# A change to a kernel

A Trainium2 kernel in Tile. Each change is traced through the code before it is run; then its result is given, and at the end why.

## The inputs

From the reference program:

~~~python
D_MODEL = 2048
BATCH = 1
SEQ = 256
DEPTH = 2
N_MIXERS = 2
N_MLA_LAYERS = (DEPTH + 1) // 2
N_SSM_LAYERS = DEPTH // 2
D_FF = 4 * D_MODEL
RMS_EPS = 1e-6
MLA_HEADS = 16
QK_NOPE_DIM = 128
QK_ROPE_DIM = 64
QK_HEAD_DIM = QK_NOPE_DIM + QK_ROPE_DIM
V_HEAD_DIM = 128
Q_LORA_RANK = 512
KV_LORA_RANK = 512
MLA_IN_DIM = Q_LORA_RANK + KV_LORA_RANK + QK_ROPE_DIM
ROPE_THETA = 10000.0
Q_BLOCK = 128
SSM_EXPAND = 2
SSM_D_INNER = SSM_EXPAND * D_MODEL
SSM_HEAD_DIM = 64
SSM_HEADS = SSM_D_INNER // SSM_HEAD_DIM
SSM_GROUPS = 8
SSM_HEADS_PER_GROUP = SSM_HEADS // SSM_GROUPS
SSM_STATE = 128
SSM_CONV_WIDTH = 4
SSM_CHUNK = 256
SSM_CONV_DIM = SSM_D_INNER + 2 * SSM_GROUPS * SSM_STATE
SSM_IN_DIM = SSM_D_INNER + SSM_CONV_DIM + SSM_HEADS
kernel_name = "hybrid_mla_mamba2_sqrelu_trunk"
~~~

The reference program's inputs, by name, type and shape:

~~~text
x: float32 [1, 256, 2048]
positions: int32 [1, 256]
mix_norm_g: float32 [2, 2048]
mlp_norm_g: float32 [2, 2048]
mlp_w_in: float32 [2, 2048, 8192]
mlp_w_out: float32 [2, 8192, 2048]
mla_w_in: float32 [1, 2048, 1088]
mla_q_norm_g: float32 [1, 512]
mla_w_uq: float32 [1, 512, 3072]
mla_kv_norm_g: float32 [1, 512]
mla_w_ukv: float32 [1, 512, 4096]
mla_qk_norm_q: float32 [1, 192]
mla_qk_norm_k: float32 [1, 192]
mla_w_o: float32 [1, 2048, 2048]
ssm_w_in: float32 [1, 2048, 10304]
ssm_conv_w: float32 [1, 4, 6144]
ssm_conv_b: float32 [1, 6144]
ssm_dt_bias: float32 [1, 64]
ssm_a_log: float32 [1, 64]
ssm_d: float32 [1, 64]
ssm_norm_g: float32 [1, 4096]
ssm_w_out: float32 [1, 4096, 2048]
~~~

## The kernel

This version passes the check below. Parts that the changes do not touch are left out, as marked.

~~~python
import math
from contextlib import ExitStack
import numpy as np
import concourse.bacc as bacc
import concourse.bass as bass
import concourse.tile as tile
from concourse import bass_utils, mybir
F32 = mybir.dt.float32
F32R = mybir.dt.float32r
I32 = mybir.dt.int32
AF = mybir.ActivationFunctionType
ALU = mybir.AluOpType
AX = mybir.AxisListType
PSUM = bass.MemoryType.PSUM
P = 128
S = 256
D = 2048
FF = 8192
EPS = 1e-6
HEADS = 16
UNITS = 8
HD = 192
GROUPS = 8
SCALE = HD ** -0.5
NEG = -1.0e30
LEAST = -3.0e38
MAGIC = 12582912.0
C_ID, C_G0, C_GQ, C_GK, C_MQ, C_TRI, C_SEL = 0, 128, 144, 336, 528, 656, 784
C_INV, C_DTB, C_ALOG, C_CW, C_CB, C_DSK, C_END = 848, 880, 944, 1008, 1200, 1248, 1312
def inv_two_pi_parts():
    from fractions import Fraction
    pi = Fraction(3141592653589793238462643383279502884197169399375105820974944592307816406286, 10 ** 75)
    rest, parts = 1 / (2 * pi), []
    for _ in range(5):
        e = math.floor(math.log2(float(rest)))
        step = Fraction(2) ** (e - 11)
        part = (rest / step).__floor__() * step
        parts.append(float(part))
        rest -= part
    return parts
class Unit:
    def __init__(self, key, nk, n, loads, make):
        self.key, self.nk, self.n, self.loads, self.make = key, nk, n, loads, make
class Load:
    def __init__(self, pool, src):
        self.pool, self.src, self.tile = pool, src, None
class Flow:
    def __init__(self, nc, pools, seq, ahead):
        self.nc, self.pools, self.ahead = nc, pools, ahead
        self.units = [u for entry in seq for u in entry(self)]
        self.loaded, self.done, self.at = 0, 0, 0
        self.split = {}
    def fetch(self, ld, cuts=None, beside=None):
        n = ld.src.shape[-1]
        ld.tile = self.pools[ld.pool].tile([P, 1024], F32, tag=ld.pool, name=f"w{ld.pool}{self.loaded}")
        for o, z in cuts or ((0, n),):
            if cuts:
                beside()
            self.nc.sync.dma_start(ld.tile[:, o:z], ld.src[:, o:z])
    def load(self, upto, cuts=None, beside=None):
        while self.loaded < min(upto, len(self.units)):
            for ld in self.units[self.loaded].loads:
                self.fetch(ld, cuts, beside)
            self.loaded += 1
    def halves(self, raw, n, step=None):
        nc = self.nc
        h = self.pools["wh"].tile([P, 1024], F32R, tag="wh", name=f"wh{self.done}")
        lo = self.pools["wl"].tile([P, 1024], F32R, tag="wl", name=f"wl{self.done}")
        for o in range(0, n, step or n):
            v = slice(o, o + (step or n))
            self.last = nc.scalar.activation(h[:, v], raw[:, v], AF.Copy)
            nc.vector.tensor_tensor(lo[:, v], raw[:, v], h[:, v].bitcast(F32), ALU.subtract)
        return h, lo
    def narrow_halves(self, raw):
        nc = self.nc
        out = []
        for q, p in enumerate(("wh", "wl")):
            t = self.pools[p].tile([P, 1024], F32R, tag=p, name=f"{p}{self.done}")
            v = t.rearrange("p (k r n) -> p k r n", r=2, n=64)
            w = raw.rearrange("p (k n) -> p k n", n=64)[:, 8 * q:8 * q + 8]
            nc.scalar.activation(v[:, :, 0], w, AF.Copy)
            nc.vector.tensor_tensor(v[:, :, 1], w, v[:, :, 0].bitcast(F32), ALU.subtract)
            out.append(t)
        return out
    def convert(self, upto):
        while self.done < min(upto, len(self.units)):
            self.load(self.done + 1)
            self.split[self.done] = self.units[self.done].make()
            self.done += 1
    def next(self, key):
        j, u = self.at, self.units[self.at]
        assert u.key == key, (u.key, key)
        self.load(j + 1 + self.ahead[0])
        self.convert(j + 1 + self.ahead[1])
        self.at += 1
        return u, self.split.pop(j)
    def more(self, key):
        return self.at < len(self.units) and self.units[self.at].key == key
    def piece(self, key):
        while True:
            u, (h, lo) = self.next(key)
            n = u.nk * u.n
            end = not self.more(key)
            yield (u.nk, h[:, :n].rearrange("p (k n) -> p k n", k=u.nk),
                   lo[:, :n].rearrange("p (k n) -> p k n", k=u.nk), end)
            if end:
                return
def classical(key, src, nk=4, n=512):
    def units(flow):
        out = []
        if n == 64:
            ld = Load("raw", src)
            return [Unit(key, nk, n, [ld], lambda: flow.narrow_halves(ld.tile))]
        for k in range(0, nk, 2):
            ld = Load("raw", src[:, k * n:(k + 2) * n])
            first = key == ("ain", "c", 0)
            out.append(Unit(key, 2, n, [ld], lambda ld=ld, f=first: flow.halves(ld.tile, 2 * n, 512 if f else None)))
        return out
    return units
def part(key, src):
    def units(flow):
        ld = Load("raw", src)
        return [Unit(key, 2, 512, [ld], lambda: flow.halves(ld.tile, 1024))]
    return units
def seven(layer, p, src):
    state = {}
    def quarter(d, i, j):
        return src[2 * i + d // 2, 2 * p + j][:, (d % 2) * 1024:(d % 2) * 1024 + 1024]
    def unit(flow, name, d):
        nc = flow.nc
        st = state.setdefault(d, {})
        add = lambda out, a, b: nc.vector.tensor_tensor(st[out].tile, st[a].tile, st[b].tile, ALU.add)
        halves = lambda q: flow.halves(st[q].tile, 1024)
        def make():
            if name == "N7":
# ... lines 136 to 139 left out
                return out
            if name == "N5" and d not in LATE5:
                add("b12", "b11", "b12")
                return halves("b12")
            if name == "N6":
# ... lines 145 to 147 left out
                return out
            return halves({"M1": "b11", "N4": "b11", "N5": "b12"}.get(name, name))
        def load(k, pool, q):
            st[k] = Load(pool, quarter(d, *q))
            return st[k]
        loads = {"M1": lambda: [load("b11", "rx", (0, 0))],
                 "N7": lambda: [load("b12", B12, (0, 1)), load("b22", "raw", (1, 1))],
                 "M2": lambda: [load("M2", "raw", (1, 0))], "N3": lambda: [load("N3", "raw", (1, 1))]}
        return Unit(("s", layer, p, name, d), 2, 512, loads.get(name, list)(), make)
    return unit
class Trunk:
    def __init__(self, tc, ctx, d, out):
        self.tc, self.nc, self.d, self.out = tc, tc.nc, d, out
        nc = self.nc
        pool = lambda name, bufs, **kw: ctx.enter_context(tc.tile_pool(name=name, bufs=bufs, **kw))
# ... lines 163 to 168 left out
        self.gb = pool("gb", 2)
        self.wp = {"raw": pool("raw", 6), "wh": pool("wh", 4), "wl": pool("wl", 4)}
        self.queue, self.pump = [], None
        self.nsm = 0
        self.uid = 0
    def name(self, s):
        self.uid += 1
        return f"{s}_{self.uid}"
    def banks(self, ctx, *sizes):
        pools = [ctx.enter_context(self.tc.tile_pool(name=name, bufs=n, space=PSUM, reuse_waits="tile"))
                 for name, n in zip(("acc", "sm", "yp"), sizes)]
        self.acc, self.sm, self.yp = pools + pools[-1:] * (3 - len(pools))
    def ps(self, pool, name):
        return pool.tile([P, 512], F32, tag=pool.name, name=self.name(name))
    def later(self, n, fn):
        self.queue.append([n, fn])
    def tick(self):
        ready = []
        for e in self.queue:
            e[0] -= 1
        ready = [e for e in self.queue if e[0] < 0]
        self.queue = [e for e in self.queue if e[0] >= 0]
        for e in ready:
            e[1]()
        if self.pump:
            self.pump()
    def drain(self):
        while self.queue:
            self.tick()
    def stat(self, n):
        return self.st.tile([P, 16], F32, tag="st", name=self.name("st"))[:, :n]
    def scratch(self):
        return self.s2.tile([P, 512], F32, tag="s2", name=self.name("s2"))
    def acc_tile(self):
        return self.ps(self.acc, "acc")
    def bank(self, wide=True):
        if wide == "acc":
            return self.acc_tile()
        self.nsm += 1
        if wide and self.nsm % 2:
            return self.ps(self.yp, "yp")
        return self.ps(self.sm, "sm")
    def ktile(self, pool, dt=F32R):
        return pool.tile([P, 4, 256], dt, tag=pool.name, name=self.name(pool.name))
    def rsqrt(self, ssq, n, width, eps=EPS, scale=None):
        nc = self.nc
        r = self.stat(n)
        if width:
            ssq, v = self.stat(n), ssq
            nc.gpsimd.tensor_scalar(ssq, v, 1.0 / width, eps, ALU.mult, ALU.add)
        nc.gpsimd.tensor_tensor(r, ssq, self.mhalf[:, :n], ALU.pow)
        return r
    def square_sum(self, src, acc, scale=1.0):
        n = src.shape[-1]
        junk = self.scratch()
        self.nc.scalar.activation(junk[:, :n], src, AF.Square, scale=scale, accum_out=acc)
    def split_out(self, h, lo, src):
        self.nc.scalar.activation(h, src, AF.Copy)
        self.nc.vector.tensor_tensor(lo, src, h.bitcast(F32), ALU.subtract)
    def transposes(self, src, h, lo, t, wide=True):
        sl = slice(t * P, (t + 1) * P)
        self.transposed(src, h[:, :, sl], lo[:, :, sl], wide)
    def transposed(self, src, h, lo, wide=True):
        b = self.bank(wide)
        for j in range(4):
            self.nc.tensor.transpose(b[:, j * P:(j + 1) * P], src[:, j * P:(j + 1) * P], self.ident)
        self.split_out(h, lo, b.rearrange("p (k n) -> p k n", k=4))
    def block(self, keys, lhs, n=512, accs=None, first=True, last=True, mid=()):
        nc = self.nc
        if accs is None:
            accs = [self.acc_tile() for _ in range(2)]
        kt = 0
        for ik, key in enumerate(keys):
            for nk, wh, wl, end in self.flow.piece(key):
                en = last and ik == len(keys) - 1 and end
                for q in range(nk):
                    for t in range(2):
                        ah, al = lhs(kt + q, t)
                        nc.tensor.matmul(accs[t][:, :n], ah, wh[:, q, :], start=first and kt + q == 0, stop=False)
                        nc.tensor.matmul(accs[t][:, :n], al, wh[:, q, :], start=False, stop=False)
                for q in range(nk):
                    for t in range(2):
                        nc.tensor.matmul(accs[t][:, :n], lhs(kt + q, t)[0], wl[:, q, :], start=False, stop=en and q == nk - 1)
                kt += nk
                if not end:
                    for fn in mid:
                        fn()
            self.tick()
        return accs
    def products(self, accs, key, lhs, kt, first, last):
        nc = self.nc
        u, (h, lo) = self.flow.next(key)
        for q in range(2):
            k = 2 * kt + q
            wh, wl = h[:, q * 512:(q + 1) * 512], lo[:, q * 512:(q + 1) * 512]
            for t, b in enumerate(accs):
                ah, al = lhs(k, t)
                nc.tensor.matmul(b, ah, wh, start=first and q == 0, stop=False)
                nc.tensor.matmul(b, ah, wl, start=False, stop=False)
                nc.tensor.matmul(b, al, wh, start=False, stop=last and q == 1)
    def narrow_block(self, key, tiles, then, lag=1):
        nc = self.nc
        w = [t.rearrange("p (k n) -> p k n", n=P) for t in self.flow.next(key)[1]]
        acc = self.bank(False)
        for kt in range(16):
            for i in range(2):
                nc.tensor.matmul(acc[:, :256], w[kt // 8][:, kt % 8], tiles[kt // 4][i][:, kt % 4],
                                 start=kt == 0 and i == 0, stop=kt == 15 and i == 1)
        s = self.scratch()
        nc.vector.tensor_copy(s[:, :256], acc[:, :256])
        def fold():
            b = self.bank(False)
            for t in range(2):
                nc.tensor.matmul(b[:, t * 64:(t + 1) * 64], s[:, t * P:(t + 1) * P], self.cst[:, C_SEL:C_SEL + 64],
                                 start=True, stop=True)
            then(b)
        self.later(lag, fold)
        self.tick()
    def from_tiles(self, tiles, off=0):
        def lhs(kt, t):
            h, lo = tiles[(kt + off) // 4]
            sl = slice(t * P, (t + 1) * P)
            return h[:, (kt + off) % 4, sl], lo[:, (kt + off) % 4, sl]
        return lhs
    def boundary_begin(self, gain, by_tile=False):
        self.nx = {} if by_tile else [None] * 4
        self.by_tile = by_tile
        self.nx_ssq = self.stat(8)
        self.nx_gain = gain
    def gain_tile(self, src):
        t = self.gb.tile([P, 512], F32, tag="gb", name=self.name("gb"))
        self.nc.sync.dma_start(t, src)
        return t
    def finalize(self, nb, accs, wide=True):
        nc = self.nc
        g = self.gain_tile(self.nx_gain[nb])
        if not self.by_tile:
            self.nx[nb] = (self.ktile(self.xtp), self.ktile(self.xtp))
        elif nb % 2 == 0:
            for t in range(2):
                self.nx[nb // 2, t] = [self.ktile(self.xtp).rearrange("p a b -> p (a b)").rearrange("p (k n) -> p k n", n=P)
                                       for _ in range(2)]
        for t in range(2):
            if self.by_tile:
                h, lo = (v[:, 4 * (nb % 2):4 * (nb % 2) + 4] for v in self.nx[nb // 2, t])
            else:
                h, lo = (v[:, :, t * P:(t + 1) * P] for v in self.nx[nb])
            x = self.x[t][nb]
            nc.vector.tensor_tensor(x, accs[t], x, ALU.add)
            xg = self.scratch()
            nc.vector.tensor_tensor(xg, x, g, ALU.mult)
            self.square_sum(x, self.nx_ssq[:, t * 4 + nb:t * 4 + nb + 1])
            self.later(0, lambda h=h, lo=lo, xg=xg: self.transposed(xg, h, lo, wide))
    def boundary_end(self):
        self.xT = self.nx
        self.set_rstd(self.nx_ssq)
    def set_rstd(self, ssq):
        tot = self.stat(2)
        self.nc.vector.tensor_reduce(tot, ssq.rearrange("p (t n) -> p t n", t=2), AX.X, ALU.add)
        r = self.rsqrt(tot, 2, D)
        keep = self.rs_pool[self.phase % 2]
        self.phase += 1
        self.nc.gpsimd.tensor_copy(keep[:, 0:2], r)
        self.nc.gpsimd.tensor_scalar(keep[:, 2:4], r, 0.5, None, ALU.mult)
        self.rs = [keep[:, t:t + 1] for t in range(2)]
        self.rsh = [keep[:, 2 + t:3 + t] for t in range(2)]
    def add_residual(self, nb, accs):
        for t in range(2):
            x = self.x[t][nb]
            self.nc.vector.tensor_tensor(x, accs[t], x, ALU.add)
    def start(self, seq):
        nc, d = self.nc, self.d
        self.flow = Flow(nc, self.wp, seq, (6, 3))
        cst = self.c.tile([P, C_END], F32, name="cst")
        self.cst = cst
        self.ident = cst[:, C_ID:C_ID + P]
        self.mhalf = self.c.tile([P, 16], F32, name="mhalf")
        warm = self.s2.tile([P, 512], F32R, tag="s2", name="warm")
        nc.vector.memset(warm.bitcast(F32), 1.0)
        bank = self.ps(self.sm, "warmed")
        for _ in range(WARM):
            nc.tensor.matmul(bank, warm[:, :P], warm, start=True, stop=True)
        nc.gpsimd.memset(self.mhalf, -0.5)
        nc.scalar.dma_start(cst[:, C_G0:C_GQ], d["cst"][:, C_G0:C_GQ])
        nc.scalar.activation(self.stat(1), self.mhalf[:, :1], AF.Copy)
        raws = [self.ktile(self.k4, F32) for _ in range(4)]
        parts = [(0, slice(k, k + 1)) for k in range(4)] + [(1, slice(0, 2)), (1, slice(2, 4)), (2, slice(0, 4)), (3, slice(0, 4))]
        def some_x():
            j, k = parts.pop(0)
            nc.sync.dma_start(raws[j][:, k], d["xT"][j][:, k])
        self.flow.load(2, ((0, 512), (512, 1024)), some_x)
        for u in range(3, 7):
            some_x()
            self.flow.load(u)
        self.pos = self.c.tile([P, 2], I32, name="pos")
        self.x = [[self.res.tile([P, 512], F32, name=f"x{t}{n}") for n in range(4)] for t in range(2)]
        self.rs_pool = [self.c.tile([P, 4], F32, name=f"rs{i}") for i in range(2)]
        self.phase = 0
        self.xT = [(self.ktile(self.xtp), self.ktile(self.xtp)) for _ in range(4)]
        def split_x(j, ks):
            h, lo = self.xT[j]
            for k in ks:
                g = cst[:, C_G0 + 4 * j + k:C_G0 + 4 * j + k + 1]
                if (j, k) == (0, 0):
                    nc.vector.tensor_scalar(h[:, k], raws[j][:, k], g, None, ALU.mult)
                else:
                    nc.scalar.activation(h[:, k], raws[j][:, k], AF.Copy, scale=g)
                nc.vector.scalar_tensor_tensor(lo[:, k], raws[j][:, k], g, h[:, k].bitcast(F32), ALU.mult, ALU.subtract)
        split_x(0, (0,))
        self.flow.convert(1)
        split_x(0, (1, 2))
        self.flow.convert(2)
        split_x(0, (3,))
        self.flow.load(7)
        nc.sync.dma_start(cst[:, :C_G0], d["cst"][:, :C_G0])
        nc.sync.dma_start(cst[:, C_GQ:], d["cst"][:, C_GQ:])
# ... lines 385 to 389 left out
        def stats(n):
            for t in range(2):
                nc.sync.dma_start(self.x[t][n], d["x"][t * P:(t + 1) * P, n * 512:(n + 1) * 512])
                self.square_sum(self.x[t][n], ssq[:, t * 4 + n:t * 4 + n + 1])
            if n == 3:
                self.set_rstd(ssq)
        for n, at in enumerate(X_AT):
            self.later(at, lambda n=n: stats(n))
    def mlp(self, layer, gain):
        with ExitStack() as ctx:
            self.banks(ctx, 4, 2, 2)
            mp = ctx.enter_context(self.tc.tile_pool(name="mlp", bufs=1, reuse_waits="tile"))
            for name, n in (("rx", 4), ("ry", 1)):
                self.flow.pools[name] = ctx.enter_context(self.tc.tile_pool(name=name, bufs=n, reuse_waits="tile"))
            self.flow.ahead = (4, 3)
            self.mlp_body(mp, layer, gain)
    def combinations(self, mp, xa):
        nc = self.nc
        f, S = {}, {}
        def whole(i, t):
            pool = "rx" if len(f) < 3 else "ry"
            f[i, t] = self.flow.pools[pool].tile([P, 1024], F32, tag=pool, name=self.name("xf"))
            h, lo = (v.rearrange("p k n -> p (k n)").bitcast(F32) for v in xa[i, t])
            nc.vector.tensor_tensor(f[i, t], h, lo, ALU.add)
            return f[i, t]
        def put(name, src, pool):
            S[name] = [(self.ktile(self.xtp).rearrange("p a b -> p (a b)") if pool is None else
                        pool.tile([P, 1024], F32R, name=self.name("s" + name))).rearrange("p (k n) -> p k n", n=P)
                       for _ in range(2)]
            self.split_out(*[v.rearrange("p k n -> p (k n)") for v in S[name]], src)
        def less(out, a, b):
            nc.vector.tensor_tensor(out, a, b, ALU.subtract)
            return out
        def one():
            a21, a11 = whole(0, 1), whole(0, 0)
            a22 = whole(1, 1)
            less(a22, a21, a22)
            put("N5", a22, mp)
            f["s1"] = a22
        def two():
            put("N7", less(f[0, 1], f[0, 1], f[0, 0]), mp)
            put("N6", less(f[0, 0], f[0, 0], f["s1"]), mp)
            a12 = whole(1, 0)
            less(a12, a12, f[0, 0])
        def three():
            put("N3", f[1, 0], None)
        return S, (one, two, three)
    def mlp_body(self, mp, layer, gain):
# ... lines 438 to 440 left out
        def hidden(r, pp, j, t):
            nc.scalar.activation(r, r, AF.Square)
            if (pp, j) not in us:
                us[pp, j] = (self.ktile(self.k4), self.ktile(self.k4))
            h, lo = us[pp, j]
            return lambda wide: self.transposes(r, h, lo, t, wide)
        def relu(src, t):
            r = self.scratch()
            nc.scalar.activation(r, src, AF.Relu, scale=rs[t])
            return r
        def lhs_x(kt, t):
            return [v[:, kt % 8] for v in xa[kt // 8, t]]
        def lhs_u(pp):
            return self.from_tiles([us[pp, 0], us[pp, 1]])
        S, steps = self.combinations(mp, xa)
        S["M1"], S["N4"], S["M2"] = xa[0, 0], xa[1, 1], xa[1, 0]
        out, bank, v, count = {}, {}, {}, {}
        due = []
        at = [0.0, 0.0]
        def when(us, fn):
            due.append((at[0] + us, fn))
        def move(us):
            at[0] += us
            for e in [e for e in due if e[0] <= at[0]]:
                due.remove(e)
                e[1]()
        def turn(r, p, j, t, us):
            fn = hidden(r, p, j, t)
            at[1] = max(at[0] + us, at[1] + TR_GAP)
            due.append((at[1], lambda: fn(False)))
        def pair_of_banks(pool):
            return [pool.tile([P, 512], F32, tag=pool.name, name=self.name(pool.name)) for _ in range(2)]
        sub = lambda o, a, b: nc.vector.tensor_tensor(o, a, b, ALU.subtract)
        plus = lambda o, a, b: nc.vector.tensor_tensor(o, a, b, ALU.add)
        def relu_in_place(r, t):
            nc.scalar.activation(r, r, AF.Relu, scale=rs[t])
            return r
# ... lines 478 to 505 left out
        for tok in tokens:
            key = (tok[0], layer) + tok[1:]
            if tok[0] == "s":
# ... lines 509 to 512 left out
                if count.setdefault(name, 0) % 4 == 0:
                    pool = self.sm if name == "N7" else self.acc
                    bank[name] = pool.tile([P, 512], F32, tag=pool.name, name=self.name("st"))
# ... lines 516 to 559 left out
    def result(self, t, nb, cols, acc):
        x = self.x[t][nb][:, cols]
        self.nc.vector.tensor_tensor(x, acc[:, cols], x, ALU.add)
        self.nc.sync.dma_start(self.out[t * P:(t + 1) * P, nb * 512 + cols.start:nb * 512 + cols.stop], x)
    def last_block(self, keys, lhs):
        units = [(wh, wl) for key in keys for nk, wh, wl, end in self.flow.piece(key)]
        for t, cols in ((0, slice(0, 512)), (1, slice(0, 256)), (1, slice(256, 512))):
            acc = self.acc_tile()
            for i, (wh, wl) in enumerate(units):
                for q in range(2):
                    ah, al = lhs(2 * i + q, t)
                    for a, w in ((ah, wh), (al, wh), (ah, wl)):
                        self.nc.tensor.matmul(acc[:, cols], a, w[:, q, cols], start=i + q == 0 and w is wh and a is ah,
                                              stop=i == len(units) - 1 and q == 1 and w is wl)
            self.result(t, 3, cols, acc)
    def rope_tables(self, mp):
        nc = self.nc
        self.cc = mp.tile([P, 4, 64], F32, name="cc")
        self.ss = mp.tile([P, 4, 64], F32, name="ss")
        posf = self.stat(2)
        nc.vector.tensor_copy(posf, self.pos)
        ang = mp.tile([P, 2, 2, 32], F32, name="ang")
        inv = self.cst[:, C_INV:C_INV + 32]
        raw = mp.tile([P, 2, 32], F32, name="angr")
        for t in range(2):
            nc.vector.tensor_scalar(raw[:, t], inv, posf[:, t:t + 1], None, ALU.mult)
        hi = mp.tile([P, 2, 32], F32R, name="angh")
# ... lines 587 to 590 left out
        tot = mp.tile([P, 128], F32, name="angs")
        pr = mp.tile([P, 128], F32, name="angp")
        rd = mp.tile([P, 128], F32, name="angq")
        def fraction(v, c=MAGIC):
            nc.vector.tensor_scalar(rd, v, c, c, ALU.add, ALU.subtract)
            nc.vector.tensor_tensor(v, v, rd, ALU.subtract)
# ... lines 597 to 631 left out
    def rope(self, mp, x):
        nc = self.nc
        m = x.shape[2]
        cc, ss = (v.rearrange("p (t h) f -> p t h f", t=2)[:, :, 0:m] for v in (self.cc, self.ss))
        a = mp.tile([P, 4, 64], F32, tag="ropea", name=self.name("ra"), bufs=1).rearrange("p (t h) f -> p t h f", t=2)[:, :, 0:m]
        b = mp.tile([P, 4, 64], F32, tag="ropeb", name=self.name("rb"), bufs=1).rearrange("p (t h) f -> p t h f", t=2)[:, :, 0:m]
        nc.gpsimd.tensor_tensor(a, x, cc, ALU.mult)
        nc.gpsimd.tensor_tensor(b[:, :, :, 0:32], x[:, :, :, 32:64], ss[:, :, :, 0:32], ALU.mult)
        nc.gpsimd.tensor_tensor(b[:, :, :, 32:64], x[:, :, :, 0:32], ss[:, :, :, 32:64], ALU.mult)
        nc.gpsimd.tensor_tensor(x, a, b, ALU.add)
# ... lines 642 to 656 left out
    def mla(self, gain):
        nc, d = self.nc, self.d
        with ExitStack() as ctx:
            mp = ctx.enter_context(self.tc.tile_pool(name="mla", bufs=1, reuse_waits="tile"))
            self.mla_body(mp, gain)
    def mla_body(self, mp, gain):
        nc, d = self.nc, self.d
        cq = [mp.tile([P, 4, 256], F32R, name=f"cq{i}") for i in range(2)]
        ckv = [mp.tile([P, 4, 256], F32R, name=f"ckv{i}") for i in range(2)]
        mask = mp.tile([P, 384], F32, name="mask")
        def setup():
            nc.gpsimd.memset(mask[:, P:256], 0.0)
            for o in (0, 256):
                nc.scalar.activation(mask[:, o:o + P], self.cst[:, C_MQ:C_MQ + P], AF.Copy)
            self.rope_tables(mp)
        self.later(2, setup)
        xT = self.from_tiles(self.xT)
        accs = self.block([("ain", "c", q) for q in range(4)], xT)
        for fn in self.latent(accs, d["kvg"], ckv):
            self.later(3, fn)
        accs = self.block([("ain", "q", q) for q in range(4)], xT)
        lat = self.latent(accs, d["qg"], cq)
        kro = mp.tile([P, 2, 64], F32, name="kro")
        krss = mp.tile([P, 4], F32, name="krss")
        kraw = mp.tile([P, 2, 64], F32, name="kraw")
        def k_rope(b):
            for t in range(2):
                nc.vector.tensor_scalar(kraw[:, t], b[:, t * 64:(t + 1) * 64], self.rs[t], None, ALU.mult)
                for h in range(2):
                    self.square_sum(kraw[:, t], krss[:, 2 * t + h:2 * t + h + 1], scale=HD ** -0.5)
                nc.vector.tensor_tensor(kro[:, t], kraw[:, t], self.cst[:, C_GK + 128:C_GK + 192], ALU.mult)
            nc.vector.tensor_scalar(krss, krss, EPS, None, ALU.add)
# ... lines 689 to 693 left out
        U = [dict() for _ in range(UNITS)]
        def s0q(u):
            U[u]["q"] = self.block([("uq", u)], cqT, n=384)
        def q_stats(u):
            accs = U[u]["q"]
            ssq = self.stat(4)
            for t in range(2):
                for h in range(2):
                    self.square_sum(accs[t][:, h * HD:(h + 1) * HD], ssq[:, 2 * t + h:2 * t + h + 1])
            U[u]["qr"] = self.rsqrt(ssq, 4, HD)
        def q_norm(u):
            accs, r = U[u]["q"], U[u]["qr"]
            qn = mp.tile([P, 2, 2 * HD], F32, tag="qn", name=f"qn{u}", bufs=2)
            for turned in (True, False):
                for t in range(2):
                    for h in range(2):
                        o, i, n = (256 + h * 64, P, 64) if turned else (h * P, 0, P)
                        nc.vector.scalar_tensor_tensor(qn[:, t, o:o + n], accs[t][:, h * HD + i:h * HD + i + n],
                                                       r[:, 2 * t + h:2 * t + h + 1], gq[:, i:i + n], ALU.mult, ALU.mult)
                if turned:
                    self.rope(mp, qn[:, :, 256:384].rearrange("p t (h f) -> p t h f", h=2))
            U[u]["qn"] = qn
        def s0kv(u, mid=()):
            accs = self.block([("ukv", u)], ckvT, mid=mid)
            v = mp.tile([P, 2, 2, P], F32, tag="v", name=f"v{u}", bufs=3)
            ssq, tot = self.stat(4), self.stat(4)
            for t in range(2):
                for h in range(2):
                    self.square_sum(accs[t][:, h * P:(h + 1) * P], ssq[:, 2 * t + h:2 * t + h + 1], scale=HD ** -0.5)
            nc.gpsimd.tensor_tensor(tot, ssq, krss, ALU.add)
            for t in range(2):
                nc.scalar.activation(v[:, t].rearrange("p h f -> p (h f)"), accs[t][:, 256:512], AF.Copy)
            U[u]["kv"], U[u]["kr"], U[u]["v"] = accs, self.rsqrt(tot, 4, 0), v
        def k_norm(u):
            accs, r = U[u]["kv"], U[u]["kr"]
            kn = mp.tile([P, 2, 2 * HD], F32, tag="kn", name=f"kn{u}", bufs=2)
            for t in range(2):
                for h in range(2):
                    rc = r[:, 2 * t + h:2 * t + h + 1]
                    nc.vector.scalar_tensor_tensor(kn[:, t, h * P:(h + 1) * P], accs[t][:, h * P:(h + 1) * P], rc, gk[:, 0:P],
                                                   ALU.mult, ALU.mult)
                    nc.scalar.activation(kn[:, t, 256 + h * 64:320 + h * 64], kro[:, t], AF.Copy, scale=rc)
            U[u]["kn"] = kn
# ... lines 737 to 787 left out
        def s3(u):
            p = U[u]["p"]
            pT = self.ktile(self.xtp, F32).rearrange("p a b -> p (a b)")
            for h in range(2):
                b = self.bank()
                for i in range(3):
                    nc.tensor.transpose(b[:, i * P:(i + 1) * P], p[:, h * 384 + i * P:h * 384 + (i + 1) * P], self.ident)
                if h == 0:
                    nc.vector.tensor_copy(pT[:, 0:384], b[:, 0:384])
                else:
                    nc.scalar.activation(pT[:, 384:768], b[:, 0:384], AF.Copy)
            U[u]["pT"] = pT
        def s4(u):
            pT, v = U[u]["pT"], U[u]["v"]
            b = self.bank()
            for h in range(2):
                o = h * 256
                nc.tensor.matmul(b[:, o:o + 256], v[:, 0, h], pT[:, h * 384:h * 384 + 256], start=True, stop=False)
                nc.tensor.matmul(b[:, o + P:o + 256], v[:, 1, h], pT[:, h * 384 + 256:h * 384 + 384], start=False, stop=True)
            h, lo = oT[u // 2]
            k = (u % 2) * 2
            self.split_out(h[:, k:k + 2], lo[:, k:k + 2], b.rearrange("p (k n) -> p k n", k=2))
            U[u].clear()
        lhs = self.from_tiles(oT)
        wo = lambda nb, qs: [("wo", q, nb) for q in qs]
        def wob(nb, q, accs=None):
            return self.block(wo(nb, [q]), self.from_tiles(oT, 4 * q), accs=accs, first=q == 0, last=q == 3)
# ... lines 815 to 861 left out
    def ssm(self, gain):
        with ExitStack() as ctx:
            self.banks(ctx, 4, 4)
            sp = ctx.enter_context(self.tc.tile_pool(name="ssm", bufs=1, reuse_waits="tile"))
            dp = ctx.enter_context(self.tc.tile_pool(name="cum", bufs=1, space=bass.MemoryType.DRAM))
            self.ssm_body(sp, dp, gain)
    def ssm_body(self, sp, dp, gain):
        nc, d, cst = self.nc, self.d, self.cst
        lhs_x = self.from_tiles(self.xT)
        xT, rs = self.xT, self.rs
        dt = sp.tile([P, 2, 64], F32, name="dt")
        cumT = sp.tile([P, 2, 64], F32, name="cumT")
        edge = sp.tile([P, 2, 64], F32, name="edge")
        cumD = dp.tile([32, 2 * S], F32, name="cumD")
        cb, fm, xg, xd, yT, ws = {}, {}, {}, {}, {}, {}
        waiting, ready, gated = [], set(), set()
        at, due = [0.0, 0.0], []
        count = [0]
        def when(us, fn):
            count[0] += 1
            due.append((at[0] + us, count[0], fn))
        def small(us, fn, gap=2.6):
            at[1] = max(at[0] + us, at[1] + gap)
            when(at[1] - at[0], fn)
        def move(us):
            at[0] += us
            while due and min(due)[0] <= at[0]:
                e = min(due)
                due.remove(e)
                e[2]()
# ... lines 892 to 894 left out
        def evac(accs):
            ev = []
            for t in range(2):
                e = self.scratch()
                nc.scalar.activation(e, accs[t], AF.Copy, scale=rs[t])
                ev.append(e)
            return ev
        def conv(ev, ct, dst, after, lag=5):
# ... lines 903 to 923 left out
        def bc_done(name, i, accs):
            t = self.ktile(self.k4, F32)
            fm[name, i] = t
            def after():
                if ("B", i) in fm and ("C", i) in fm and name == "C":
                    for g in range(4 * i, 4 * i + 4):
                        small(7, lambda g=g: cb_group(g))
            conv(evac(accs), (32 if name == "B" else 40) + 4 * i,
                 lambda j, a: t[:, 2 * j:2 * j + 2].rearrange("p a b -> p (a b)"), after, 8)
        def cb_group(g):
            B, C = fm["B", g // 4][:, g % 4], fm["C", g // 4][:, g % 4]
            b = self.ps(self.sm, "sm")
            nc.tensor.matmul(b[:, 0:256], B[:, 0:P], C, start=True, stop=True)
            nc.tensor.matmul(b[:, 256:384], B[:, P:256], C[:, P:256], start=True, stop=True)
            at[0] += 0.65
            t = sp.tile([P, 3, P], F32, name=f"cb{g}")
            for i in range(2):
                nc.vector.tensor_tensor(t[:, i], b[:, 2 * i * P:2 * i * P + P], diagonal(), ALU.mult)
            nc.scalar.activation(t[:, 2], b[:, P:256], AF.Copy)
            cb[g] = t
        def dt_products():
            w = [t.rearrange("p (k n) -> p k n", n=P) for t in self.flow.next(("si", "dt", 0, 0))[1]]
            acc = self.ps(self.sm, "sm")
            for kt in range(16):
                for i in range(2):
                    nc.tensor.matmul(acc[:, :256], w[kt // 8][:, kt % 8], xT[kt // 4][i][:, kt % 4],
                                     start=kt == 0 and i == 0, stop=kt == 15 and i == 1)
            v = self.scratch()
            nc.vector.tensor_copy(v[:, :256], acc[:, :256])
            def fold():
                b = self.ps(self.sm, "sm")
                for t in range(2):
                    nc.tensor.matmul(b[:, t * 64:(t + 1) * 64], v[:, t * P:(t + 1) * P], cst[:, C_SEL:C_SEL + 64],
                                     start=True, stop=True)
                dt_chain(b)
            small(4, fold)
        def dt_chain(b):
            work = self.scratch()
            v, e, z, q = (work[:, i * P:(i + 1) * P].rearrange("p (t h) -> p t h", t=2) for i in range(4))
            for t in range(2):
                nc.vector.scalar_tensor_tensor(v[:, t], b[:, t * 64:(t + 1) * 64], rs[t], cst[:, C_DTB:C_DTB + 64],
                                               ALU.mult, ALU.add)
            more = self.scratch()
            s, la = (more[:, i * P:(i + 1) * P].rearrange("p (t h) -> p t h", t=2) for i in range(2))
            aneg = more[:, 256:320]
# ... lines 969 to 981 left out
            for t in range(2):
                nc.vector.scalar_tensor_tensor(la[:, t], dt[:, t], -1.0, aneg, ALU.mult, ALU.mult)
            ones = self.scratch()
            nc.gpsimd.memset(ones[:, 0:P], 1.0)
            keep = self.scratch()
            cum = keep[:64, 0:256]
            def cums():
                b = self.ps(self.sm, "sm")
                nc.tensor.matmul(b[:64, 0:P], la[:, 0], diagonal(), start=True, stop=True)
                nc.tensor.matmul(b[:64, P:256], la[:, 0], ones[:, 0:P], start=True, stop=False)
                nc.tensor.matmul(b[:64, P:256], la[:, 1], diagonal(), start=False, stop=True)
                at[0] += 0.7
                nc.scalar.activation(cum, b[:64, 0:256], AF.Copy)
                nc.scalar.dma_start(cumD.rearrange("a (b s) -> (a b) s", b=2), cum)
                small(2, back)
            def back():
                b = self.ps(self.sm, "sm")
                for t in range(2):
                    nc.tensor.transpose(b[:, t * 64:(t + 1) * 64], cum[:, t * P:(t + 1) * P], self.ident[:64, :64])
                nc.tensor.matmul(b[:, 128:192], ones[:, 0:P], la[:, 0], start=True, stop=True)
                at[0] += 0.4
                nc.vector.tensor_copy(cumT.rearrange("p t h -> p (t h)"), b[:, 0:128])
                for t in range(2):
                    nc.vector.tensor_tensor(edge[:, t], b[:, 128:192], cumT[:, t], ALU.subtract)
                nc.scalar.activation(edge[:, 0], edge[:, 0], AF.Exp)
                nc.scalar.activation(edge[:, 1], edge[:, 1], AF.Exp, scale=-1.0)
                nc.vector.tensor_tensor(edge[:, 0], edge[:, 0], dt[:, 0], ALU.mult)
            small(15, cums)
        def x_done(g, accs):
# ... lines 1011 to 1013 left out
            def dst(j, a):
                fmx[j] = a
                return a
            def back(t):
# ... lines 1018 to 1022 left out
                x = sp.tile([P, 512], F32, tag="xtm", name=f"xtm{g}_{t}", bufs=XTM)
                nc.scalar.activation(x, b, AF.Copy)
                w = sp.tile([P, 512], F32, tag="xd", name=f"xd{g}_{t}", bufs=XD)
                nc.vector.tensor_tensor(heads_of(w), heads_of(x), spread(dt[:, t], g), ALU.mult)
                xg[g][t], xd[g][t] = x, w
                if t == 0:
                    xw = self.scratch()
                    nc.gpsimd.tensor_tensor(heads_of(xw), heads_of(x), spread(edge[:, 0], g), ALU.mult)
                    small(6, lambda: across(xw))
# ... lines 1032 to 1036 left out
            def across(xw):
                b = self.ps(self.sm, "sm")
                nc.tensor.matmul(b, cb[g][:, 2], xw, start=True, stop=True)
                at[0] += 0.9
                far = self.scratch()
                nc.vector.tensor_tensor(heads_of(far), heads_of(b), spread(edge[:, 1], g), ALU.mult)
                nc.gpsimd.tensor_tensor(xg[g][1], xg[g][1], far, ALU.add)
            def after():
                small(10, lambda: back(0))
                small(10, lambda: back(1))
            conv(ev, 4 * g, dst, after)
        def heads(g):
            cm = []
            for i in range(4):
                m = sp.tile([P, 2, 2, P], F32, tag="cm", name=f"cm{g}_{i}", bufs=4)
                nc.sync.dma_start(m.rearrange("p a t n -> p (a t n)"), cumD[4 * g + i:4 * g + i + 1].to_broadcast([P, 2 * S]))
                cm.append(m)
            def exponent(i):
                for k in range(2):
                    for t in range(2):
                        h = 8 * g + 2 * i + k
                        nc.scalar.activation(cm[i][:, k, t], cm[i][:, k, t], AF.Relu, bias=cumT[:, t, h:h + 1], scale=-1.0)
            def decay():
                for m in cm:
                    nc.scalar.activation(m, m, AF.Exp, scale=-1.0)
                scores = cb[g][:, 0:2].rearrange("p t n -> p (t n)").unsqueeze(1).to_broadcast([P, 2, 2 * P])
                for m in cm:
                    v = m.rearrange("p a t n -> p a (t n)")
                    nc.vector.tensor_tensor(v, v, scores, ALU.mult)
                small(10, product)
            def product():
                y = [self.ps(self.yp, "y") for t in range(2)]
                for t in range(2):
                    for i in range(8):
                        o = slice(i * 64, (i + 1) * 64)
                        for r in (slice(0, 64), slice(64, 128)):
                            nc.tensor.matmul(y[t][r, o], cm[i // 2][:, i % 2, t, r], xd[g][t][:, o], start=True, stop=True)
                at[0] += 1.8
# ... lines 1075 to 1080 left out
                def done():
                    ready.add(g)
                    gate(g)
# ... lines 1084 to 1087 left out
        def z_done(g, accs):
            ws[g] = []
            for t in range(2):
                w = self.scratch()
                nc.scalar.activation(w, accs[t], AF.Silu, scale=rs[t])
                ws[g].append(w)
            gate(g)
        def gate(g):
            if g not in ready or g not in ws:
                return
            ng = self.gain_tile(d["sng"][g])
            ssq = self.stat(2)
            for t in range(2):
                x = xg[g][t]
                nc.gpsimd.tensor_tensor(x, ws[g][t], x, ALU.mult)
                self.square_sum(x, ssq[:, t:t + 1])
            r = self.rsqrt(ssq, 2, 512)
            yT[g] = (self.ktile(self.k4), self.ktile(self.k4))
            for t in range(2):
                nc.vector.scalar_tensor_tensor(ws[g][t], xg[g][t], r[:, t:t + 1], ng, ALU.mult, ALU.mult)
            def turn(t):
                sl = slice(t * P, (t + 1) * P)
                b = self.ps(self.sm, "sm")
                for j in range(4):
                    nc.tensor.transpose(b[:, j * P:(j + 1) * P], ws[g][t][:, j * P:(j + 1) * P], self.ident)
                at[0] += 0.45
                self.split_out(yT[g][0][:, :, sl], yT[g][1][:, :, sl], b.rearrange("p (k n) -> p k n", k=4))
            small(10, lambda: turn(0))
            small(10, lambda: turn(1))
            small(12, lambda: gated.add(g))
        done = {"B": lambda i, a: bc_done("B", i, a), "C": lambda i, a: bc_done("C", i, a), "x": x_done, "z": z_done}
        accs = None
        for tok in ssm_plan():
            kind = tok[0]
            if kind == "dt":
                dt_products()
                move(3.9)
            elif kind == "o":
                _, i, nb, o = tok
                if o == 0:
                    assert 2 * i in gated and 2 * i + 1 in gated, (tok, at[0], gated)
                    out = [self.acc_tile() for _ in range(2)]
                self.products(out, ("so", i, nb, o), self.from_tiles(yT_of(yT, i)), o, o == 0, o == 3)
                if o == 3:
                    self.add_residual(nb, out)
                move(2.72)
            else:
                _, name, i, o = tok
                if o == 0:
                    accs = [self.acc_tile() for _ in range(2)]
                self.products(accs, ("si", name, i, o), lhs_x, o, o == 0, o == 7)
                if o % 2:
                    self.tick()
                if o == 7:
                    done[name](i, accs)
                move(2.72)
        while due:
            assert at[0] < 1e6
            move(max(0.0, min(due)[0] - at[0]))
        assert len(gated) == GROUPS
        self.boundary_begin(gain, True)
        for pair in ((0, 1), (2, 3)):
            accs = {}
            for nb in pair:
                accs[nb] = self.block([("so", 6, nb)], self.from_tiles(yT_of(yT, 3)), last=False)
            for nb in pair:
                self.block([("so", 7, nb)], self.from_tiles([yT[7]]), accs=accs[nb], first=False)
                self.finalize(nb, accs[nb], False)
        self.boundary_end()
def yT_of(yT, i):
    return [yT[2 * i], yT[2 * i + 1]]
XTM, XD = 6, 4
def ssm_plan():
    out = []
    for step in SSM_ORDER:
        if step == "dt0":
            out.append(("dt",))
            continue
        kind, i = step[0], int(step[1])
        if kind == "o":
            for nb in range(4) if len(step) == 2 else [int(c) for c in step[2:]]:
                out += [("o", i, nb, o) for o in range(4)]
        else:
            out += [("u", kind, i, o) for o in range(8)]
    return out
X_AT = (1, 2, 3, 3)
SSM_ORDER = ["B0", "dt0", "C0", "x0", "x1", "B1", "C1", "z0", "z1", "x2", "x3", "o0", "z2", "z3", "x4", "x5", "o1",
             "z4", "z5", "x6", "x7", "o201", "z6", "z7", "o223"]
B12 = "raw"
WARM = 7
LATE5 = ()
TR = (10, 8, 7, 7, 5)
TR_GAP = 4
PAUSE = 2.7
def merged(p, blocks):
    main = [(n, d) for d in range(4) for n in ("M1", "N7", "N5", "N6") if n != "N5" or d not in LATE5]
# ... lines 1184 to 1191 left out
    def ready(n, d):
        if n in ("N4", "N5"):
            return t >= done.get(("N6", d), 1e9) + 12 or (n, d) in main
        if n == "M2":
            return t >= done.get(("M1", 3), 1e9) + 7
        if n == "N3":
            return t >= max(done.get((q, 3), 1e9) for q in ("N5", "N6")) + 7
        return True
    while main or late or second or units:
        op = next((q for q in (late, main, second) if q and ready(*q[0])), None)
        filler = t >= rest and len(units) > (4 if p == 7 and op else 0)
        if filler and (op is None or work > t * ve / pe - 2):
            b, o = units.pop(0)
            out.append(b + (o,))
# ... lines 1206 to 1208 left out
        else:
# ... lines 1210 to 1212 left out
            out.append(("s", p, n, d))
            t, work = t + 1.36, work + (1.22 if n == "N5" and d in LATE5 else vector.get(n, 2.44))
            done[n, d] = t
            if n in ("N5", "N6") and d == 3 and {("N5", 3), ("N6", 3)} <= set(done):
                work += 2.73
            elif d == 3 and n in ("N4", "M2", "N3"):
                work += 0.68
    return out
def plan():
    out = [("c", 0, 0, o) for o in range(8)]
    for p in range(1, 8):
        first = [(("o", p - 2, 3), 4)] if p > 1 else [(("c", 0, 1), 8)]
        out += merged(p, first + [(("o", p - 1, nb), 4) for nb in range(4 if p == 7 else 3)])
    return out
def sequence(d):
    seq = []
    add = lambda *a: seq.append(classical(*a))
# ... lines 1230 to 1245 left out
    def mlp(i):
        mi, mo = d[f"mi{i}"], d[f"mo{i}"]
        unit = [seven(i, p, mi) for p in range(8)]
        for tok in plan():
            if tok[0] == "s":
                seq.append(lambda flow, t=tok: [unit[t[1]](flow, *t[2:])])
            else:
                kind, p, j, o = tok
# ... lines 1254 to 1261 left out
    for tok in ssm_plan():
        if tok[0] == "dt":
            add(("si", "dt", 0, 0), d["sidt"], 16, 64)
        else:
            kind, name, i, o = tok
            src = d["so"][2 * name + o // 2, i] if kind == "o" else d["si"][o // 2, col(name, i)]
            seq.append(part((("so",) if kind == "o" else ("si",)) + (name, i, o), src[:, (o % 2) * 1024:(o % 2) * 1024 + 1024]))
    for pair in ((0, 1), (2, 3)):
        for k in (6, 7):
# ... lines 1271 to 1274 left out
def trunk(tc, d, out):
    with ExitStack() as ctx:
        ctx.enter_context(tc.manual_schedule(engines={mybir.EngineType.PE}))
        k = Trunk(tc, ctx, d, out)
        with ExitStack() as front:
            k.banks(front, 8)
            k.start(sequence(d))
            k.mla(d["g"][0])
        k.mlp(0, d["g"][1])
        k.ssm(d["g"][2])
        k.mlp(1, None)
        k.drain()
def pieces(w, n=512):
    K, N = w.shape
    return np.ascontiguousarray(w.reshape(K // 512, 4, P, N // n, n).transpose(0, 3, 2, 1, 4)).reshape(K // 512, N // n, P, 4 * n)
def narrow(w):
    return np.ascontiguousarray(w.reshape(16, P, 64).transpose(1, 0, 2)).reshape(P, 1024)
def rows(v, n):
    return np.ascontiguousarray(np.broadcast_to(v.reshape(-1, 1, n), (v.size // n, P, n)))
def kernel(x, positions, mix_norm_g, mlp_norm_g, mlp_w_in, mlp_w_out,
# ... lines 1295 to 1311 left out
    for i in range(2):
        a[f"mi{i}"] = pieces(f(mlp_w_in)[i])
        a[f"mo{i}"] = pieces(f(mlp_w_out)[i])
    a["si"] = pieces(wi[:, :10240])
    a["sidt"] = narrow(wi[:, 10240:])
    a["so"] = pieces(f(ssm_w_out)[0])
    a["g"] = np.stack([rows(f(mlp_norm_g)[0], 512), rows(f(mix_norm_g)[1], 512), rows(f(mlp_norm_g)[1], 512)])
    a["qg"] = rows(f(mla_q_norm_g)[0], 512)[0]
    a["kvg"] = rows(f(mla_kv_norm_g)[0], 512)[0]
    a["sng"] = rows(f(ssm_norm_g)[0], 512)
    one = np.ones((P, P), np.float32)
    upper = np.triu(one, 1)
# ... lines 1324 to 1333 left out
    d = {k: nc.dram_tensor(k, v.shape, I32 if k == "pos" else F32, kind="ExternalInput").ap() for k, v in a.items()}
    out = nc.dram_tensor("out", (S, D), F32, kind="ExternalOutput").ap()
# ... lines 1336 to 1340 left out
~~~

## The check

Each version is built for the chip and then run in the instruction-level simulator with its race detector on. The run must end, and the outputs must be finite and agree with the reference within bounds. A version can fail by a data race, a semaphore race, a deadlock, NaN or inf, wrong values, a read of memory that it has not written, or a refusal by the build. The simulator fills memory that was never written with NaN and refuses most reads of bytes that still belong to an earlier tile. Tile gives a tile its slot at its first write; tiles of one tag take their slots in the order in which the code first writes them, while other ready work may be reordered; a deadlock over slots is found when the kernel is built. The race detector takes semaphore waits and drains, with what follows from them, as order. Queue order serves between TensorE's matmuls and transposes, except in the row-tile case below; on another engine it does not order a compute instruction's write after an earlier compute instruction's read, whatever the distance. It also counts as data races, when nothing orders them, two engines on one PSUM bank and 32-partition quadrant, reads included; two matmuls from different row tiles of one tiling mode into one bank and quadrant; and two Pool instructions in which different Q7 cores both read or both write the same 16 partitions, the cores being counted from each operand's start partition. A wait on an engine's compute instruction covers its earlier compute instructions. Most reads of SBUF or PSUM bytes last written under another tensor's name are refused, padding included.

## Change 1, to the kernel above

~~~diff
--- before.py
+++ after.py
@@ -266,6 +266,19 @@
                 nc.tensor.matmul(b, ah, wh, start=first and q == 0, stop=False)
                 nc.tensor.matmul(b, ah, wl, start=False, stop=False)
                 nc.tensor.matmul(b, al, wh, start=False, stop=last and q == 1)
+    def products_rows(self, accs, key, lhs, kt, first, last):
+        nc = self.nc
+        u, (h, lo) = self.flow.next(key)
+        for q in range(2):
+            k = 2 * kt + q
+            wh, wl = h[:, q * 512:(q + 1) * 512], lo[:, q * 512:(q + 1) * 512]
+            for t in range(2):
+                a, al = lhs(k, t)
+                for i, (x, w) in enumerate(((a, wh), (a, wl), (al, wh))):
+                    for r in range(2):
+                        sl = slice(64 * r, 64 * r + 64)
+                        nc.tensor.matmul(accs[2 * t + r], x[sl], w[sl], start=first and q == 0 and i == 0,
+                                         stop=last and q == 1 and i == 2)
     def narrow_block(self, key, tiles, then, lag=1):
         nc = self.nc
         w = [t.rearrange("p (k n) -> p k n", n=P) for t in self.flow.next(key)[1]]
@@ -1133,9 +1146,18 @@
                 move(2.72)
             else:
                 _, name, i, o = tok
+                rows = (name, i) == ("z", 1)
                 if o == 0:
-                    accs = [self.acc_tile() for _ in range(2)]
-                self.products(accs, ("si", name, i, o), lhs_x, o, o == 0, o == 7)
+                    accs = [self.acc_tile() for _ in range(4 if rows else 2)]
+                run = self.products_rows if rows else self.products
+                run(accs, ("si", name, i, o), lhs_x, o, o == 0, o == 7)
+                if rows and o == 7:
+                    for t in range(2):
+                        e = self.scratch()
+                        nc.scalar.activation(e, accs[2 * t + 1], AF.Copy)
+                        nc.vector.tensor_tensor(e, accs[2 * t], e, ALU.add)
+                        accs[t] = e
+                    accs = accs[:2]
                 if o % 2:
                     self.tick()
                 if o == 7:
~~~

### Trace

1. The diff, hunk by hunk.
- Hunk 1 adds `products_rows`. Each 128-deep matmul of `products` becomes two 64-deep matmuls on `x[sl]`, `w[sl]` with `sl` = 0:64 or 64:128, written to `accs[2 * t + r]`. It reads the `wh`/`wl` tiles and `self.xT`, and writes PSUM tiles of tag `acc`.
- Hunk 2 sets `rows` for the block `("z", 1)` only, takes 4 `acc_tile()` instead of 2, and at `o == 7` adds a ScalarE Copy and a VectorE add into a `self.scratch()` tile (tag `s2`). `accs[0]` and `accs[1]` are then SBUF tiles handed to `z_done`.

2. Are the half-depth operands legal? For `r = 0` both operands start at partition 0, for `r = 1` both start at 64, and the output is a whole [128, 512] tile from partition 0. The Trainium skill, "TensorE: Matmul & The Clock Gate", states that the tile row comes from where `lhsT` and `rhs` start, at 0/32/64/96, and the column from where the output starts. The positions are (0, 0) and (64, 0). N is 512, one bank. The dtype is F32R as in `products`. The Trainium skill does not say whether F32R may be row-tiled, so a build refusal stays an open, unsupported risk.

3. Do two row tiles meet in one bank inside z1? The index `2 * t + r` gives tiles 0 and 2 to row tile 0 and tiles 1 and 3 to row tile 64. `ps` makes each a [128, 512] F32 tile, 2 KiB per partition, a full bank, and all four are live together. Each bank therefore sees one row tile for o = 0 to 7. The Trainium skill, "PSUM — Partial Sum Buffer", warns that different row tiles must not write one bank at once, and `accs[2 * t + r]` separates them.

4. Do the neighbouring blocks collide with those row tiles? On TensorE the neighbours are z0's last `products` matmuls before and x2's first after, all 128 deep. The `small` matmuls fired by `move` go to `sm` or `yp`; `banks(ctx, 4, 4)` gives `pools + pools[-1:]`, so `yp` is the `sm` pool and not `acc`. A bank passes from z0 to z1 only after the Silu reads in `z_done(0)`, and from z1 to x2 only after the Copy and the add. Each handover runs through a wait on another engine under `reuse_waits="tile"`. No other block uses 64-row tiles on `acc`.

5. Are the flags right? `start=first and q == 0 and i == 0` has no term in `t` or `r`. At o = 0, q = 0, i = 0 it is true once for each of the four tiles: (t, r) = (0,0), (0,1), (1,0), (1,1). Each start clears only its own bank. At o = 3 both flags are false. At o = 7, q = 1, i = 2, `stop` is true once per tile. Each tile receives 8 × 2 × 3 = 48 matmuls, the same count per tile as `products`.

6. Are the values the same? `k = 2 * o + q` runs 0 to 15. `from_tiles` gives `xT[k // 4]`, plane `k % 4`, columns `t * 128` onward: k = 0 is tile 0 plane 0, k = 7 is tile 1 plane 3, k = 15 is tile 3 plane 3. `x[sl]` cuts the partition axis, which is the contraction, and `w[sl]` cuts the same rows. The triples (a, wh), (a, wl), (al, wh) match `products`. The sum of tiles `2t` and `2t + 1` is the full product, differing only by fp32 summation order.

7. Does the merge loop overwrite an entry before reading it? At t = 0 it reads `accs[1]` (Copy) and `accs[0]` (add), then sets `accs[0] = e`. At t = 1 it reads `accs[3]` and `accs[2]`, untouched indices, then sets `accs[1] = e`; the old `accs[1]` was consumed at t = 0. `accs[:2]` holds both sums in token order. The Copy applies no scale, so `scale=rs[t]` in `z_done` is applied once.

8. Are the merge instructions legal and ordered? `tensor_tensor(e, accs[2 * t], e, ALU.add)` has one PSUM input and one SBUF input, within the limit of one PSUM tensor input. ScalarE reads banks 1 and 3 of the four, VectorE banks 0 and 2, so no bank has two readers. `e` is written whole by the Copy under its own name before the add reads it. The chain Copy, add, Silu is a set of tile dependencies for which Tile emits the waits. The Silu reads `e` and writes a different tile `w`, and an activation accepts an SBUF source.

9. Do four `acc` tiles fit? The pool has 4 slots. The order around the change is B1, C1, z0, z1, x2. C1's pair is released by `evac` inside `bc_done`, z0's pair by the Silu lines, both traced at their own o = 7. At z1, o = 0, q = 0, t = 0 takes the two banks C1 held, and t = 1 takes z0's two, which need `z_done(0)`'s activations. Those need z0's matmuls, already ahead in TensorE order, and two `s2` slots traced before z1. No earlier `out` pair is open: o0 starts after x3. x2's first matmul needs tiles 0 and 1 released by the t = 0 merge, traced before it.

10. Can the two extra `s2` tiles close a cycle? The size of `s2` is in the left-out lines of `__init__`, and `conv` is left out. The new cost is that TensorE stops at z1's second token half until Silu z0 has its slots, and at x2 until the first `e` has one. The holders at that point include `ws[0]` (2 tiles), any `far`/`xw`, and what `conv` of C1 keeps. Timing in `move` is unchanged, so `product`, `gate(0)` and `turn` are traced at the same places. In the passing order `z_done(1)` takes 2 slots for `ws[1]` at this point, with TensorE free to run on into x2. Now the merge and `ws[1]` take e0, e1, w0, w1: w0 is written while e0 and e1 are live, and w1 while e1 and w0 are live, e0 being freed by its Silu. For these four tiles alone the peak is 3 instead of 2. If `turn` for group 0 is traced after x2's start and the pool is one slot short, w0 waits; but x2 needs only e0 and e1 to be placed, which is the same 2 slots, so TensorE reaches x2. x3 reuses banks freed by the t = 1 merge, also satisfied. A cycle would need ScalarE work for x2 behind w0, which depends on the unseen size.

11. Weighing. Flags, indices, banks and values close on printed lines. The riskiest new access is the pair of row-tile matmuls running together, closed by `accs[2 * t + r]` giving each row tile its own full bank. Two risks remain possible and unproven: a slot deadlock on `s2` from one more live tile, and a refusal of 64-row F32R operands. Neither follows from a printed line. The version is expected to pass.

Verdict before the run: it passes the check (chance of passing: 72 in 100).

### Result

The version passed the check. It also gave the right result on a Trainium2 chip.

## Why change 1 passed

A near version failed with a data race:

~~~text
PsumBankConflict: PSUM bank conflict (core 0): PE WRITE(acc_775_10356) and the earlier PE WRITE(acc_775_10356) both use PSUM bank 2, partitions 0-31, and nothing orders them: the earlier instruction is PE instruction #5212 and engine PE is only synchronized with PE instructions through #5167. PSUM collision: two Tensor Engine matmuls from different row tiles (stationary operands at SBUF partitions 0 and 64, tiling mode 64x128) write the same PSUM bank quadrant (partitions 0-127 and 0-127) without ordering. The PE array runs different row tiles of one tiling mode concurrently; on trn2 this is NRT error 1004 (PSUM_COLLISION) at 4 or more fp32 columns per matmul and silently wrong sums at 1-2 c [cut]
~~~

From that version to this one:

~~~diff
--- before.py
+++ after.py
@@ -273,23 +273,11 @@
             k = 2 * kt + q
             wh, wl = h[:, q * 512:(q + 1) * 512], lo[:, q * 512:(q + 1) * 512]
-            ops = [lhs(k, t) for t in range(2)]
-            pairs = [[(a, wh), (a, wl), (al, wh)] for a, al in ops]
-            for i in range(3):
-                for n, (t, r) in enumerate(((0, 0), (1, 1), (0, 1), (1, 0))):
-                    a, w = pairs[t][i]
-                    sl = slice(64 * r, 64 * r + 64)
-                    nc.tensor.matmul(accs[t], a[sl], w[sl], start=first and q == 0 and i == 0 and n < 2,
-                                     stop=last and q == 1 and i == 2 and n >= 2)
-    def products_cols(self, accs, key, lhs, kt, first, last):
-        nc = self.nc
-        u, (h, lo) = self.flow.next(key)
-        for q in range(2):
-            k = 2 * kt + q
-            wh, wl = h[:, q * 512:(q + 1) * 512], lo[:, q * 512:(q + 1) * 512]
-            for t, b in enumerate(accs):
-                ah, al = lhs(k, t)
-                for i, (a, w) in enumerate(((ah, wh), (ah, wl), (al, wh))):
-                    for r in (slice(0, 64), slice(64, 128)):
-                        nc.tensor.matmul(b[r], a[:, r], w, start=first and q == 0 and i == 0, stop=last and q == 1 and i == 2)
+            for t in range(2):
+                a, al = lhs(k, t)
+                for i, (x, w) in enumerate(((a, wh), (a, wl), (al, wh))):
+                    for r in range(2):
+                        sl = slice(64 * r, 64 * r + 64)
+                        nc.tensor.matmul(accs[2 * t + r], x[sl], w[sl], start=first and q == 0 and i == 0,
+                                         stop=last and q == 1 and i == 2)
     def narrow_block(self, key, tiles, then, lag=1):
         nc = self.nc
@@ -1159,8 +1147,16 @@
             else:
                 _, name, i, o = tok
+                rows = (name, i) == ("z", 1)
                 if o == 0:
-                    accs = [self.acc_tile() for _ in range(2)]
-                run = {("z", 1): self.products_rows}.get((name, i), self.products)
+                    accs = [self.acc_tile() for _ in range(4 if rows else 2)]
+                run = self.products_rows if rows else self.products
                 run(accs, ("si", name, i, o), lhs_x, o, o == 0, o == 7)
+                if rows and o == 7:
+                    for t in range(2):
+                        e = self.scratch()
+                        nc.scalar.activation(e, accs[2 * t + 1], AF.Copy)
+                        nc.vector.tensor_tensor(e, accs[2 * t], e, ALU.add)
+                        accs[t] = e
+                    accs = accs[:2]
                 if o % 2:
                     self.tick()
~~~

The risk is the split of each 128-deep matmul into halves on `x[sl]`, `w[sl]`, starting at partitions 0 and 64. These are two row tiles. The deciding rule is in the Trainium skill, "PSUM — Partial Sum Buffer": matmuls from different row tiles must not write one bank and quadrant at once. At 4 or more fp32 columns this gives error 1004, and these matmuls write 512. The message states the same rule.

The near version wrote both halves to `accs[t]`. In the order `((0, 0), (1, 1), (0, 1), (1, 0))`, `accs[0]` gets row tile 0 at n = 0 and row tile 64 at n = 2. That is likely the pair in the message, which names two PE writes to `acc_775_10356` in bank 2, with stationary operands at partitions 0 and 64. One matmul to another bank in between orders nothing. That version on a chip: not run.

This version writes `accs[2 * t + r]`, with `range(4 if rows else 2)` supplying four full-bank tiles. Each bank takes 48 matmuls from one row tile only, and the Copy and add join the halves afterwards. The original `products` accumulates into one bank safely because its matmuls are 128 deep, so TensorE queue order serves.

The trace in hindsight. The forecast was right. Step 3 decided it: `accs[2 * t + r]` gives each row tile its own bank.

Step 9, "x2's first matmul needs tiles 0 and 1", is false: it needs one free `acc` slot. Step 10, "x2 needs only e0 and e1", is false: the t = 0 merge frees two slots, so e0 alone suffices.

Step 9's claim of which banks z1 inherits was a guess. Steps 4 and 10 rested on the left-out `conv`, `back` and `s2` size.

The build passing settles the `s2` deadlock doubt. The build and the chip result settle the doubt over 64-row F32R operands.

To carry over. When a change splits a matmul along the contraction so that its operands start at different partitions, check that each row tile writes its own PSUM tile, that the pool has slots for all of them at once, and that the partial sums are added afterwards.
